# A change to a kernel

A Trainium2 kernel in Tile for eight cores. Each change is traced through the code before it is run; then its result is given, and at the end why.

## The inputs

From the reference program:

~~~python
D_MODEL = 1024
BATCH = 1
SEQ = 256
DEPTH = 2
HEAD_DIM = 64
N_MIXERS = 2
MOBA_HEADS = 16
MOBA_BLOCK = 256
MOBA_TOPK = 3
MOBA_Q_CHUNK = 32
DIL_GROUPS = ((128, 1), (512, 4), (2048, 16))
DIL_HEADS_PER_GROUP = 4
DIL_HEADS = DIL_HEADS_PER_GROUP * len(DIL_GROUPS)
DIL_BLOCK = 128
D_FF = 4 * D_MODEL
ROPE_THETA = 10000.0
LN_EPS = 1e-5
DEEPNORM_ALPHA = (2.0 * DEPTH) ** 0.25
DEEPNORM_BETA = (8.0 * DEPTH) ** -0.25
N_LAYERS_A = (DEPTH + N_MIXERS - 1) // N_MIXERS
N_LAYERS_B = DEPTH // N_MIXERS
kernel_name = "hybrid_moba_dilated_sqrelu_deepnorm"
_drawn_inputs = setup_float32
def setup_float32(seed: int = 0) -> dict:
    key = jax.random.key(0)
    ks = jax.random.split(key, 12)
    f32 = jnp.float32
    moba_w = MOBA_HEADS * HEAD_DIM
    dil_w = DIL_HEADS * HEAD_DIM
    x = jax.random.normal(ks[0], (BATCH, SEQ, D_MODEL), f32)
    moba_w_qkv = jax.random.normal(ks[1], (N_LAYERS_A, D_MODEL, 3 * moba_w), f32) * D_MODEL ** -0.5
    moba_w_o = jax.random.normal(ks[2], (N_LAYERS_A, moba_w, D_MODEL), f32) * (moba_w ** -0.5 * DEEPNORM_BETA)
    dil_w_qkv = jax.random.normal(ks[3], (N_LAYERS_B, D_MODEL, 3 * dil_w), f32) * D_MODEL ** -0.5
    dil_w_o = jax.random.normal(ks[4], (N_LAYERS_B, dil_w, D_MODEL), f32) * (dil_w ** -0.5 * DEEPNORM_BETA)
    mlp_w_in = jax.random.normal(ks[5], (DEPTH, D_MODEL, D_FF), f32) * D_MODEL ** -0.5
    mlp_w_out = jax.random.normal(ks[6], (DEPTH, D_FF, D_MODEL), f32) * (D_FF ** -0.5 * DEEPNORM_BETA)
    ln_mix_g = 1.0 + 0.02 * jax.random.normal(ks[7], (DEPTH, D_MODEL), f32)
    ln_mix_b = 0.02 * jax.random.normal(ks[8], (DEPTH, D_MODEL), f32)
    ln_mlp_g = 1.0 + 0.02 * jax.random.normal(ks[9], (DEPTH, D_MODEL), f32)
    ln_mlp_b = 0.02 * jax.random.normal(ks[10], (DEPTH, D_MODEL), f32)
    return {"x": x, "moba_w_qkv": moba_w_qkv, "moba_w_o": moba_w_o,
            "dil_w_qkv": dil_w_qkv, "dil_w_o": dil_w_o,
            "mlp_w_in": mlp_w_in, "mlp_w_out": mlp_w_out,
            "ln_mix_g": ln_mix_g, "ln_mix_b": ln_mix_b,
            "ln_mlp_g": ln_mlp_g, "ln_mlp_b": ln_mlp_b}
def setup_float32(seed=0):
    import zlib
    import numpy as np
    out = dict(_drawn_inputs(seed))
    spreads = {}
    factors = {}
    for name, (base, spread) in spreads.items():
        noise = np.random.default_rng([zlib.crc32(name.encode()), seed]).standard_normal(out[name].shape)
        drawn = base * np.exp(spread * noise) if base else spread * noise
        out[name] = __import__('jax').numpy.asarray(drawn.astype(out[name].dtype))
    for name, factor in factors.items():
        out[name] = (out[name] * factor).astype(out[name].dtype)
    return out
def setup_inputs():
    return {k: jnp.asarray(v).astype(jnp.bfloat16) for k, v in setup_float32(0).items()}
~~~

## The kernel

This version passes the check below. Parts that the changes do not touch are left out, as marked.

~~~python
import numpy as np
import ml_dtypes
import concourse.bass as bass
from concourse import mybir
BF = mybir.dt.bfloat16
F32 = mybir.dt.float32
ACT = mybir.ActivationFunctionType
ALU = mybir.AluOpType
AX = mybir.AxisListType
ALPHA = float((2.0 * 2) ** 0.25)
EPS = 1e-5
NEG = -1.0e30
D = 1024
def input_shard_spec():
    m = ("core_a", "core_b", "hbm")
    return {
        "mlp_w_in": (None, None, m),
        "mlp_w_out": (None, m, None),
    }
def _tables():
    inv = 1.0 / (10000.0 ** (np.arange(0, 64, 2, dtype=np.float32) / 64))
    ang = np.arange(256, dtype=np.float32)[:, None] * inv[None, :]
    cos, sin = np.cos(ang).T, np.sin(ang).T
    ident = np.eye(128)
# ... lines 25 to 38 left out
    blk = np.where(p[:, None] % 32 == p[None, :] % 32, 1.0 / D, 0.0).astype(np.float32)
    sel = np.where(np.arange(4)[:, None] == p[None, :] // 32, 1.0, 0.0).astype(ml_dtypes.bfloat16)
    return tabs, cs, mb, blk, sel
def kernel(tc, ins, outs):
# ... lines 43 to 45 left out
    PE, DV, SC, SP = nc.tensor, nc.vector, nc.scalar, nc.sync
# ... lines 47 to 50 left out
    blk_d = nc.inline_tensor(blk_np, name="blk")
    sel_d = nc.inline_tensor(sel_np, name="sel")
    ET = mybir.EngineType
# ... lines 54 to 57 left out
    ):
        uid = [0]
        def T(shape, dt=BF, name=None):
            uid[0] += 1
            return sb.tile(shape, dt, name=f"{name or 't'}{uid[0]}")
        def PS(bank, shape, dt=F32, name="p"):
            uid[0] += 1
            return pp.tile(shape, dt, name=f"{name}{uid[0]}", offset=2048 * bank)
        def gate(later, earlier):
            tc.add_manual_dep(
                later.ins, earlier.ins.name,
                mybir.DependencyInfo(mybir.DependencyClass.Sync, mybir.DependencyReason.DATA),
                reason="pace the load behind an exchange",
            )
        zero = T([128, 512], BF, "zero")
        DV.memset(zero[:], 0.0)
        scratch = PS(7, [128, 512])
        def warm(n, cols=512):
            for _ in range(n):
                PE.matmul(scratch[:, 0:cols], lhsT=zero[:, 0:128], rhs=zero[:, 0:cols], start=True, stop=True)
        tabs = T([128, 256], BF, "tabs")
        xs = T([128, 2, D], BF, "x")
        SP.dma_start(out=xs[:, 0, :], in_=x[0, 0:128, :])
        SC.dma_start(out=tabs[:], in_=tabs_d[:, :])
        SC.dma_start(out=xs[:, 1, :], in_=x[0, 128:256, :])
        cs = T([32, 512], BF, "cs")
        SC.dma_start(out=cs[:], in_=cs_d[:, :])
        pid = SP.partition_id()
        SC.preload_act_table_set("natural_log_exp_and_others")
        ident, tri = tabs[:, 0:128], tabs[:, 128:256]
        perm_t = T([128, 128], BF, "perm")
        perm = perm_t[:]
        rope = T([128, 512], BF, "rope")
        cosT, sinT = rope[:, 0:256], rope[:, 256:512]
        wqkv = ins["moba_w_qkv"][0].rearrange("(k p) f -> p k f", p=128)
        wA = []
        for t in (1, 0, 2):
            w = T([128, 8, 128], BF, "wA")
            for ks in ([slice(0, 4), slice(4, 8)] if t == 0 else [slice(0, 8)]):
                SP.dma_start(out=w[:, ks, :], in_=wqkv[:, ks, bass.ds(pid * 128 + 1024 * t, 128)])
            wA.append(w)
        wk, wq, wv = wA
        hx = T([128, 256], BF, "hx")
        SP.dma_start(
            out=hx[:],
            in_=x[0].rearrange("(t s) (c j) -> s c t j", s=8, c=4)[bass.ds(pid, 1)].rearrange("s c t j -> (s c) t j"),
        )
        sel = T([128, 128], BF, "sel")
        pc = T([128, 4, 2, 256], BF, "pc")
        nc.gpsimd.memset(sel[:], 0.0)
        nc.gpsimd.memset(pc[:], 0.0)
        nc.gpsimd.dma_start(out=sel[0:4, :], in_=sel_d[:, :])
        for i, nm in enumerate(("ln_mix_g", "ln_mix_b", "ln_mlp_g", "ln_mlp_b")):
            nc.gpsimd.dma_start(out=pc[0:4, i, :, :], in_=ins[nm].rearrange("l (c j) -> c l j", c=4))
        blk = T([128, 128], F32, "blk")
        woA = T([128, 8, D], BF, "woA")
        wo_v = ins["moba_w_o"][0].rearrange("(k p) f -> p k f", p=128)
        for i in range(4):
            SP.dma_start(out=woA[:, 2 * i:2 * i + 2, :], in_=wo_v[:, 2 * i:2 * i + 2, :])
        win = [T([128, 8, 512], BF, "win") for _ in range(2)]
        wout = [T([128, 4, D], BF, "wout") for _ in range(2)]
        def load_win(l, after, fs=(0, 1), parts=(0, 1)):
            v = ins["mlp_w_in"][l].rearrange("(k p) f -> p k f", p=128)
            for f in fs:
                for i in parts:
                    sl = slice(f + 4 * i, f + 4 * i + 3, 2)
                    d = SP.dma_start(out=win[l][:, sl, :], in_=v[:, sl, :])
                    gate(d, after)
        def load_wout(l, after, lo=0, hi=4):
            v = ins["mlp_w_out"][l].rearrange("(k p) f -> p k f", p=128)
            for i in range(lo, hi):
                d = SP.dma_start(out=wout[l][:, i, :], in_=v[:, i, :])
                gate(d, after)
        hi64 = (pid // 2) * 64
        half = pid % 2
        dqkv = ins["dil_w_qkv"][0].rearrange("(k p) f -> p k f", p=128)
        wB = T([128, 8, 9, 64], BF, "wB")
        WORD = [(1, 0), (1, 1), (0, 0), (0, 1), (1, 2), (0, 2), (2, 0), (2, 1), (2, 2)]
        def load_wB(lo, hi, after):
            for pos in range(lo, hi):
                t, g = WORD[pos]
                d = SP.dma_start(out=wB[:, :, pos, :], in_=dqkv[:, :, bass.ds(hi64 + 768 * t + 256 * g, 64)])
                gate(d, after)
        mb = T([128, 768], BF, "mb")
        woB1 = T([128, 4, D], BF, "woB1")
        woB2 = T([128, 2, D], BF, "woB2")
        dwo = ins["dil_w_o"][0].rearrange("(g h d) f -> g d h f", g=3, h=4)
        def load_B(after):
            load_win(1, after, (0,))
            SP.dma_start(out=woB1[0:64, :, :], in_=dwo[0])
            SP.dma_start(out=woB1[64:128, :, :], in_=dwo[1])
            for b_ in range(2):
                SP.dma_start(out=woB2[64 * b_:64 * b_ + 64, :, :], in_=dwo[2][:, b_::2, :])
        oA_s, oA_r = T([128, 8, 32], BF, "oAs"), T([128, 8, 32], BF, "oAr")
        oB_s, oB_r = T([128, 8, 2, 16], BF, "oBs"), T([128, 2, 8, 16], BF, "oBr")
        hT_s = [[T([128, 4, 32], BF, "hTs") for _ in range(2)] for _ in range(3)]
        hT_r = [[T([128, 2, 8, 32], BF, "hTr") for _ in range(4)] for _ in range(3)]
        pt_s = [[T([128, 8, 64], BF, "pts") for _ in range(4)] for _ in range(2)]
        pt_r = [[T([128, 8, 64], BF, "ptr") for _ in range(4)] for _ in range(2)]
        y_s, y_r = T([128, 256], BF, "ys"), T([32, 8, D], BF, "yr")
        rT_s = [T([128, 32], BF, "rTs") for _ in range(3)]
        rT_r = [T([128, 8, 32], BF, "rTr") for _ in range(3)]
        shared = [oA_r, oB_r, y_r] + sum(hT_r, []) + sum(pt_r, []) + rT_r
        NS = 25
        G = [list(range(8))]
        with tc.collective(replica_groups=G, shared_outs=[t[:] for t in shared], sems=NS) as cc:
            sem_i = [0]
            def xch2(pairs, pat):
                sem = cc.sems[sem_i[0]]
                sem_i[0] += 1
                kw = dict(rearrange=pat) if pat.split("->")[0].count("S") else dict(repeat=pat)
                inc = sum(cc.remote_dma_broadcast_einops(d, s_, remote_sem=sem, **kw) for d, s_ in pairs)
                cc.wait_inc(sem, inc, acquire=[d for d, _ in pairs])
            def xch(dst, src, pat):
                dst, src = (t[:] if not isinstance(t, bass.AP) else t for t in (dst, src))
                s = cc.sems[sem_i[0]]
                sem_i[0] += 1
                kw = dict(rearrange=pat) if pat.split("->")[0].count("S") else dict(repeat=pat)
                inc = cc.remote_dma_broadcast_einops(dst, src, remote_sem=s, **kw)
                cc.wait_inc(s, inc, acquire=[dst])
            warm(5)
            gbc = T([128, 3, 8, 32], BF, "gbc")
            DV.memset(gbc[:], 0.0)
# ... lines 181 to 190 left out
            sc_ = T([32, 2, 4, 32], BF, "ropesel")
            id32 = ident[0:32, 0:32]
            for b_ in range(4):
                DV.tensor_copy(sc_[:, 0, b_, :], id32)
                DV.tensor_scalar_mul(sc_[:, 1, b_, :], id32, 1.0 if b_ % 2 else -1.0)
            xT = T([128, 8, 256], BF, "xT")
            for t in range(2):
                for i, cp in enumerate((SC.copy, DV.tensor_copy)):
                    p = PS(2 * t + i, [128, 4, 128], BF)
                    for k in range(4):
                        PE.transpose(p[:, k, :], xs[:, t, 512 * i + 128 * k:512 * i + 128 * k + 128], ident)
                    cp(xT[:, 4 * i:4 * i + 4, 128 * t:128 * t + 128], p[:])
            p = PS(6, [128, 512])
            for i in range(2):
                PE.matmul(p[:, 256 * i:256 * i + 256], lhsT=sc_[:, i].rearrange("p b k -> p (b k)"), rhs=cs[:, 256 * i:256 * i + 256], start=True, stop=True)
            SC.copy(rope[:], p[:])
            pv_ = lambda ap: ap.rearrange("p (a b f) -> p a b f", b=2, f=32)
            for b_ in range(2):
                DV.tensor_copy(pv_(perm)[:, :, b_, :], pv_(ident)[:, :, 1 - b_, :])
            def proj(p, w):
                for k in range(8):
                    PE.matmul(p[:], lhsT=w[:, k, :], rhs=xT[:, k, :], start=(k == 0), stop=(k == 7))
            pK, pQ = PS(4, [128, 256]), PS(5, [128, 256])
            pKp, pQp = PS(6, [128, 256]), PS(0, [128, 256])
            rawk, rawq = T([128, 256], BF, "rawk"), T([128, 256], BF, "rawq")
            qr = T([128, 256], BF, "qr")
            proj(pK, wk)
            SC.copy(rawk[:], pK[:])
            warm(1)
            proj(pQ, wq)
            SC.activation(rawq[:], pQ[:], ACT.Copy, scale=0.125)
            PE.matmul(pKp[:], lhsT=perm, rhs=rawk[:], start=True, stop=True)
            tri3 = T([128, 384], BF, "tri3")
            DV.memset(tri3[:, 128:256], 0.0)
            DV.tensor_copy(tri3[:, 0:128], tri)
            DV.tensor_copy(tri3[:, 256:384], tri)
            SA = [[PS(2 + 2 * t + h, [128, 128 + 128 * t]) for h in range(2)] for t in range(2)]
            PE.matmul(pQp[:], lhsT=perm, rhs=rawq[:], start=True, stop=True)
            for t in range(2):
                for h in range(2):
                    PE.matmul(SA[t][h][:], lhsT=ident, rhs=tri3[:, 128 * t:128 + 256 * t], start=True, stop=False)
            def rot(dst, raw, pp_, cos, sin, t=None):
                rows, n = raw.shape[0], raw.shape[1]
                t1, t2 = T([rows, n], BF, "t1"), T([rows, n], BF, "t2")
                DV.tensor_mul(t1[:], raw, cos)
                DV.tensor_mul(t2[:], pp_, sin)
                if dst is not None:
                    DV.tensor_add(dst, t1[:], t2[:])
                return t1, t2
            kparts = rot(None, rawk[:], pKp[:], cosT, sinT)
            rot(qr[:], rawq[:], pQp[:], cosT, sinT)
            warm(2)
            for t in range(2):
                for h in range(2):
                    r0 = 64 * h
                    for i, kp in enumerate(kparts):
                        PE.matmul(SA[t][h][:], lhsT=qr[r0:r0 + 64, 128 * t:128 * t + 128], rhs=kp[r0:r0 + 64, 0:128 + 128 * t], start=False, stop=(i == 1), tile_position=(r0, 0))
            vA = T([128, 2, 128], BF, "vA")
            pV = PS(1, [128, 2, 128])
# ... lines 250 to 253 left out
            P_ = T([128, 2, 384], BF, "P")
            for t, (a, b) in enumerate(((0, 128), (128, 384))):
                for h in range(2):
                    DV.tensor_reduce(nm[:, h, t:t + 1], SA[t][h][:], axis=AX.X, op=ALU.max, negate=True)
                    SC.activation(P_[:, h, a:b], SA[t][h][:], ACT.Exp, bias=nm[:, h, t:t + 1])
            SC.copy(vA[:], pV[:])
            PTp = [PS(6, [128, 2, 128], BF), PS(0, [128, 2, 128], BF), PS(1, [128, 2, 128], BF)]
            PT = T([128, 6, 128], BF, "PT")
            Zp, Op = [PS(2, [128, 128]), PS(4, [128, 128])], [PS(3, [128, 128]), PS(5, [128, 128])]
            for h in range(2):
                PE.transpose(PTp[0][:, h, :], P_[:, h, 0:128], ident)
            DV.tensor_copy(PT[:, 0:2, :], PTp[0][:])
            warm(1)
            for h in range(2):
                for j in range(2):
                    PE.transpose(PTp[1 + h][:, j, :], P_[:, h, 128 + 128 * j:256 + 128 * j], ident)
                DV.tensor_copy(PT[:, 2 + 2 * h:4 + 2 * h, :], PTp[1 + h][:])
            par = T([128, 4, 2, 256], BF, "par")
            rZ = T([128, 256], F32, "rZ")
            oA_v = oA_s[:].rearrange("p s (h i) -> p h i s", h=2)
            for t in range(2):
                for dst, is_z in ((Zp[t], True), (Op[t], False)):
                    for h in range(2):
                        r0 = 64 * h
                        for j in range(t + 1):
                            blk_i = h if t == 0 else 2 + 2 * h + j
                            lt = ones[:, 0:64] if is_z else vA[:, j, r0:r0 + 64]
                            PE.matmul(dst[r0:r0 + 64, :], lhsT=lt, rhs=PT[:, blk_i, :], start=(j == 0), stop=(j == t), tile_position=(0, r0))
                cs_ = slice(128 * t, 128 * t + 128)
                SC.activation(rZ[:, cs_], Zp[t][:], ACT.Ln)
            for t in range(2):
                cs_ = slice(128 * t, 128 * t + 128)
                SC.activation(rZ[:, cs_], rZ[:, cs_], ACT.Exp, scale=-1.0)
                lastA = DV.tensor_mul(
                    oA_v[:, t], Op[t][:].rearrange("p (i s) -> p i s", s=8), rZ[:, cs_].rearrange("p (i s) -> p i s", s=8)
                )
            xch(oA_r, oA_s, "R p S f -> S p R f")
            for i in range(4):
                p = PS((6, 0, 1, 2)[i], [128, 512])
                PE.matmul(p[:], lhsT=sel[:], rhs=pc[:, i, :, :].rearrange("c l j -> c (l j)"), start=True, stop=True)
                SC.copy(par[:, i, :, :].rearrange("p l j -> p (l j)"), p[:])
            LN_ID = ((0, 0), (1, 0), (0, 1))
            gp = PS(4, [128, 3, 2, 2, 4])
            for n, (kind, li) in enumerate(LN_ID):
                for q in range(2):
                    for f in range(2):
                        PE.matmul(gp[:, n, q, f, :], lhsT=pc[:, 2 * kind + q, li, 128 * f:128 * f + 128], rhs=ident[:, 0:4], start=True, stop=True)
            warm(1)
            load_win(0, lastA)
            aI = T([128, 2, 128], BF, "aI")
            a_hi = float(np.float32(ALPHA).astype(ml_dtypes.bfloat16))
            DV.tensor_scalar_mul(aI[:, 0, :], ident, a_hi)
            DV.tensor_scalar_mul(aI[:, 1, :], ident, ALPHA - a_hi)
            col = T([128, 32], F32, "col")
            DV.tensor_reduce(col[:], ident.rearrange("p (c t) -> p t c", c=4), axis=AX.X, op=ALU.add)
            for c in range(4):
                DV.tensor_scalar_mul(blk[:, 32 * c:32 * c + 32], col[:], 1.0 / D)
            half_v = DV.partition_id() % 2
            half_s = SC.partition_id() % 2
            cosB, sinB = T([128, 256], BF, "cB"), T([128, 256], BF, "sB")
            cosq, sinq = T([128, 128], BF, "cq"), T([128, 128], BF, "sq")
            for d, s_ in ((cosB, cosT), (sinB, sinT)):
                DV.tensor_copy(d[:].rearrange("p (r t) -> p r t", r=8), s_.rearrange("p (t r) -> p r t", r=8))
            for d, s_ in ((cosq, cosT), (sinq, sinT)):
                DV.tensor_copy(d[:].rearrange("p (r i) -> p r i", r=8), s_[:, bass.ds(half_v * 128, 128)].rearrange("p (i r) -> p r i", r=8))
            for n in range(3):
                DV.tensor_copy(gbc[:, n, :, 0:2].rearrange("p (c f) q -> p c f q", f=2), gp[:, n].rearrange("p q f c -> p c f q"))
            ecol, emat = T([128, 1], BF, "ecol"), T([128, 128], BF, "emat")
            DV.tensor_add(ecol[:], ident[:, 2:3], ident[:, 3:4])
            DV.tensor_copy(emat[:], ecol[:].to_broadcast([128, 128]))
            def residual(zs, hprev, first=True):
                for f in range(2):
                    for i in range(2):
                        PE.matmul(zs[f][:], lhsT=aI[:, i, :], rhs=hprev[:, 128 * f:128 * f + 128], start=(first and i == 0), stop=(not first and i == 1))
            def stats_mm(p, st):
                for f in range(2):
                    PE.matmul(p, lhsT=blk[:], rhs=st[:, f, :], start=(f == 0), stop=(f == 1))
            gn, b_out = T([128, 256], BF, "gn"), par[:, 3, 1, :]
            DV.tensor_scalar_mul(gn[:], par[:, 2, 1, :], -1.0)
            class Out:
                def __init__(self, zs, mean_bank, sq_bank):
                    self.zs = zs
                    self.zg = T([128, 256], F32, "zg")
                    self.S, self.Q = T([128, 2], F32, "S"), T([128, 2], F32, "Q")
                    self.junk = T([128, 2, 128], BF, "junk")
                    self.mean, self.sq = PS(mean_bank, [128, 1])[:], PS(sq_bank, [128, 1])[:]
                def stats(self, f):
                    fs = slice(128 * f, 128 * f + 128)
                    DV.tensor_reduce(self.S[:, f:f + 1], self.zs[f][:], axis=AX.X, op=ALU.add)
                    SC.activation(self.junk[:, f, :], self.zs[f][:], ACT.Square, accum_out=self.Q[:, f:f + 1])
                    DV.tensor_mul(self.zg[:, fs], self.zs[f][:], gn[:, fs])
                def finish(self, eps_ap, dst):
                    sd, b, rs = (T([128, 1], F32, "lnsc") for _ in range(3))
                    for f in range(2):
                        for p, c in ((self.mean, self.S), (self.sq, self.Q)):
                            PE.matmul(p, lhsT=blk[:], rhs=c[:, f:f + 1], start=(f == 0), stop=(f == 1))
                    DV.scalar_tensor_tensor(b[:], self.mean, self.mean, eps_ap, ALU.mult, ALU.subtract, reverse1=True)
                    SC.activation(sd[:], self.sq, ACT.Sqrt, bias=b[:])
                    t1 = T([128, 256], F32, "lt1")
                    DV.scalar_tensor_tensor(t1[:], gn[:], self.mean, self.zg[:], ALU.mult, ALU.subtract)
                    DV.reciprocal(rs[:], sd[:])
                    DV.scalar_tensor_tensor(dst, t1[:], rs[:], b_out, ALU.mult, ALU.add)
            class Fold:
                def __init__(self, n, zs, st_bank, t_banks, eps_ap):
                    self.n, self.zs, self.st_bank = n, zs, st_bank
                    kind, li = LN_ID[n]
                    self.g, self.b = par[:, 2 * kind, li, :], par[:, 2 * kind + 1, li, :]
                    st = T([128, 2, 2], F32, "st")
                    junk = T([128, 2, 128], BF, "junk")
                    zg = T([128, 256], BF, "zg")
                    tp = [PS(b_, [128, 128], BF) for b_ in t_banks]
                    def S(f):
                        DV.tensor_reduce(st[:, f, 0:1], zs[f][:], axis=AX.X, op=ALU.add)
                    def Q(f):
                        SC.activation(junk[:, f, :], zs[f][:], ACT.Square, accum_out=st[:, f, 1:2])
                    def Z(f):
                        fs = slice(128 * f, 128 * f + 128)
                        DV.tensor_mul(zg[:, fs], zs[f][:], self.g[:, fs])
                        PE.transpose(tp[f][:], zg[:, fs], ident)
                    def send(f):
                        e = (SC.copy if f == 0 else DV.tensor_copy)(hT_s[n][f][:].rearrange("p c t -> p (c t)"), tp[f][:])
                        pairs = [(hT_r[n][2 * f + cp][:], hT_s[n][f][:, 2 * cp:2 * cp + 2, :]) for cp in range(2)]
                        for p_ in ([pairs] if f else [pairs[:1], pairs[1:]]):
                            xch2(p_, "R p c t -> S p c R t")
                        return e
                    self.st, self.eps_ap = st, eps_ap
                    def first():
                        Z(0)
                        S(0)
                        send(0)
                        Q(0)
                    def second():
                        Z(1)
                        S(1)
                        Q(1)
                        self.sent = send(1)
                    def both():
                        Z(0)
                        Z(1)
                        send(0)
                        Q(0)
                        S(1)
                        S(0)
                        Q(1)
                        self.sent = send(1)
                    self.first, self.second, self.both = first, second, both
                def scalars(self, want_rs):
# ... lines 401 to 416 left out
                    self.nv, self.nm, self.rs = nv, nm_, rs
                def rows(self, bank):
                    n = self.n
                    p = scratch[:, 0:32] if bank is None else PS(bank, [128, 32])[:]
                    PE.matmul(p, lhsT=sTx[n][0:32].rearrange("t c q -> t (c q)"), rhs=ident[0:32, 0:32], start=True, stop=True)
                    e = DV.tensor_copy(rT_s[n][:], p)
                    xch(rT_r[n], rT_s[n], "R p t -> S p R t")
                    return e
                def centred(self):
                    self.t1 = T([128, 256], F32, "ct")
                    for f in range(2):
                        fs = slice(128 * f, 128 * f + 128)
                        DV.scalar_tensor_tensor(self.t1[:, fs], self.zs[f][:], self.nm[:], self.g[:, fs], ALU.add, ALU.mult)
                def h(self, dt):
                    h = T([128, 256], dt, "h")
                    DV.scalar_tensor_tensor(h[:], self.t1[:], self.rs[:], self.b, ALU.mult, ALU.add)
                    return h
            def uv_mm(n, p, w, ks, r):
                for i, k in enumerate(ks):
                    PE.matmul(p[32 * i:32 * i + 32, :], lhsT=gbc[:, n, k, :], rhs=w[:, k, :], start=(r == 0), stop=(r == 1), tile_position=(0, 32 * i))
            def hT_chunk(n, k):
                c, f = k // 2, k % 2
                return hT_r[n][2 * f + c // 2][:, c % 2, :, :].rearrange("p r t -> p (r t)")
            KF = [[0, 2, 4, 6], [1, 3, 5, 7]]
            zA = [PS(3, [128, 128]), PS(5, [128, 128])]
            for R in range(8):
                for f in range(2):
                    for c in range(4):
                        PE.matmul(zA[f][32 * c:32 * c + 32, :], lhsT=oA_r[:, R, :], rhs=woA[:, R, 256 * c + 128 * f:256 * c + 128 * f + 128], start=(R == 0), stop=False, tile_position=(0, 32 * c))
            residual(zA, hx[:], False)
            warm(2)
            def mlp_uv(l, n, bank):
                uvp = PS(bank, [128, 512])
                uv_mm(n, uvp, win[l], KF[0], 0)
                return uvp, lambda: uv_mm(n, uvp, win[l], KF[1], 1)
            def mlp_fold(l, F, rows_bank, uvp, after_rows=None, after_p=None, nxt=None, late_uv=None, gap=None):
                n = F.n
                uvs = T([128, 512], BF, "uvs")
                F.scalars(False)
                if late_uv:
                    late_uv()
                SC.copy(uvs[:], uvp[:])
                if not nxt:
                    SC.preload_act_table_set("sqrt_and_others")
                a = T([128, 4, 256], BF, "a")
                up = [PS(b_, [128, 256]) for b_ in (0, 1, 2, 6)]
                def up_mm(j, k):
                    PE.matmul(up[j][:], lhsT=win[l][:, k, 128 * j:128 * j + 128], rhs=hT_chunk(n, k), start=(k == 0), stop=False)
                for k in (0, 2):
                    for j in range(4):
                        up_mm(j, k)
                ge = F.rows(rows_bank)
                F.centred()
                for j in range(4):
# ... lines 471 to 476 left out
                DV.tensor_scalar(ve[:], F.nv[:], -1.0, F.eps_ap, ALU.mult, ALU.add)
                DV.tensor_scalar_mul(va[:], ve[:], ALPHA)
                DV.tensor_scalar(epn[:], ve[:], ve[:], EPS, ALU.mult, ALU.mult)
                h32 = F.h(F32)
                hs = T([128, 2, 256], BF, "hs")
                DV.tensor_scalar_mul(hs[:, 0, :], h32[:], va[:])
                DV.scalar_tensor_tensor(hs[:, 1, :], h32[:], va[:], hs[:, 0, :], ALU.mult, ALU.subtract)
                rows = rT_r[n][:].rearrange("p r t -> p (r t)")
                for j in range(4):
                    for k in KF[1]:
                        up_mm(j, k)
                    PE.matmul(up[j][:], lhsT=uvs[:, 128 * j:128 * j + 128], rhs=rows, start=False, stop=True)
                    r = T([128, 256], F32, "r")
                    SC.activation(r[:], up[j][:], ACT.Relu)
                    DV.tensor_mul(a[:, j, :], r[:], r[:])
                po = [[PS(b_, [128, 256]) for b_ in bb] for bb in ((4, 5), (3, 0), (6, 4), (5, 3))]
                def mm_out(qs, js, cis=(0, 1)):
                    for j in js:
                        for q in qs:
                            f, cp = q // 2, q % 2
                            for ci in cis:
                                m = 2 * (2 * cp + ci) + f
                                PE.matmul(po[q][ci][:], lhsT=wout[l][:, j, 128 * m:128 * m + 128], rhs=a[:, j, :], start=(j == 0), stop=(j == 3))
                def piece(q):
                    dv = pt_s[l][q][:].rearrange("p s (c t) -> p c s t", c=2)
                    s8_ = lambda ap: ap.rearrange("p (s t) -> p s t", s=8)
                    r = DV.tensor_copy(dv[:, 0], s8_(po[q][0][:]))
                    SC.copy(dv[:, 1], s8_(po[q][1][:]))
                    xch(pt_r[l][q], pt_s[l][q], "R p S f -> S p R f")
                    if after_p:
                        after_p(q, r)
                mm_out([0, 1], range(3))
                for q in range(2):
                    mm_out([q], [3])
                    piece(q)
                zs = [PS(1, [128, 128]), PS(2, [128, 128])]
                for q in range(2, 4):
                    for ci in range(2):
                        mm_out([q], range(4), (ci,))
                    piece(q)
                for f in range(2):
                    for i in range(2):
                        PE.matmul(zs[f][:], lhsT=ident, rhs=hs[:, i, 128 * f:128 * f + 128], start=(i == 0), stop=False)
                G_ = Fold(nxt, zs, 0, (6, 4), epn[:]) if nxt else Out(zs, 0, 7)
                for f in range(2):
                    for cp in range(2):
                        if f == 1 and cp == 0 and nxt:
                            warm(1)
                            G_.first()
                        for R in range(8):
                            PE.matmul(zs[f][64 * cp:64 * cp + 64, :], lhsT=pt_r[l][2 * f + cp][:, R, :], rhs=ident, start=False, stop=(R == 7), tile_position=(0, 64 * cp))
                    if not nxt:
                        G_.stats(f)
                if gap:
                    G_.gap = gap()
                if nxt:
                    G_.second()
                    return G_
                return G_, epn
            F0 = Fold(0, zA, None, (6, 1), epst[:])
            F0.both()
            load_wout(0, F0.sent, 0, 1)
            pre, late = mlp_uv(0, 0, 4)
            def rows0(ge):
                load_wout(0, ge, 1, 4)
                load_wB(0, 4, ge)
            wBf = wB[:].rearrange("p k b f -> p k (b f)")
            uvk, uvv = T([128, 384], BF, "uvk"), T([128, 192], BF, "uvv")
            def gap0():
                uvp1 = PS(5, [128, 384])
                for r in range(2):
                    uv_mm(1, uvp1, wBf[:, :, 0:384], KF[r], r)
                return uvp1
            F1 = mlp_fold(0, F0, None, pre, rows0, lambda q, i: load_wB(*((4, 5), (5, 6), (6, 6), (6, 7))[q], i), nxt=1, late_uv=late, gap=gap0)
            load_wB(7, 8, F1.sent)
            SP.dma_start(
                out=mb[:],
                in_=mb_d[:, :, :, :].rearrange("h q g k -> h q (g k)")[bass.ds(half, 1)].rearrange("h q k -> (h q) k"),
            )
            pk = [PS(b_, [128, 256]) for b_ in (6, 4, 0)]
            pv = [PS(1 + t, [128, 192]) for t in range(2)]
            uvp2 = PS(6, [128, 192])
            def kqproj(i, ks):
                for k in ks:
                    PE.matmul(pk[i][:], lhsT=wBf[:, k, 128 * i:128 * i + 128], rhs=hT_chunk(1, k), start=(k == 0), stop=False)
            rows1 = rT_r[1][:].rearrange("p r t -> p (r t)")
            def kqfin(i):
                PE.matmul(pk[i][:], lhsT=uvk[:, 128 * i:128 * i + 128], rhs=rows1, start=False, stop=True)
            def vmm(t, ks):
                for k in ks:
                    PE.matmul(pv[t][:], lhsT=hT_chunk(1, k)[:, 128 * t:128 * t + 128], rhs=wBf[:, k, 384:576], start=(k == 0), stop=False)
            kqproj(0, KF[0][0:2])
            F1.scalars(True)
            SC.copy(uvk[:], F1.gap[:])
            kqproj(0, KF[0][2:])
            kqproj(1, KF[0])
# ... lines 573 to 594 left out
            SG = [SB01[:, 0:256], SB01[:, 512:768], SB2[:]]
# ... lines 596 to 653 left out
            PB = T([128, 3, 256], BF, "PB")
            PTB = T([128, 3, 2, 128], BF, "PTB")
# ... lines 656 to 658 left out
            OB, ZB = PS(3, [128, 2, 128]), PS(1, [128, 128])
# ... lines 660 to 707 left out
            PIECES = [(0, 0, 4), (1, 0, 2), (1, 2, 4)]
            for i, c0, c1 in PIECES:
# ... lines 710 to 713 left out
                for c in range(c0, c1):
                    frm = slice(32 * c + 16 * i, 32 * c + 16 * i + 16)
                    inc += cc.remote_dma_broadcast_einops(y_r[to, :, 256 * c:256 * c + 256], y_s[frm], remote_sem=s_y, repeat="R p f -> S p R f")
                cc.wait_inc(s_y, inc, acquire=[y_r[to, :, 256 * c0:256 * c1]])
        ov = out[0].rearrange("(t r) f -> t r f", r=8)
        for i, c0, c1 in PIECES:
# ... lines 720 to 725 left out
~~~

## The check

Each version is built for the chip and then run in the instruction-level simulator with its race detector on. The run must end, and the outputs must be finite and agree with the reference within bounds. A version can fail by a data race, a semaphore race, a deadlock, NaN or inf, wrong values, a read of memory that it has not written, or a refusal by the build. The simulator fills memory that was never written with NaN and refuses most reads of bytes that still belong to an earlier tile. Tile gives a tile its slot at its first write; tiles of one tag take their slots in the order in which the code first writes them, while other ready work may be reordered; a deadlock over slots is found when the kernel is built. The race detector takes semaphore waits and drains, with what follows from them, as order. Queue order serves between TensorE's matmuls and transposes, except in the row-tile case below; on another engine it does not order a compute instruction's write after an earlier compute instruction's read, whatever the distance. It also counts as data races, when nothing orders them, two engines on one PSUM bank and 32-partition quadrant, reads included; two matmuls from different row tiles of one tiling mode into one bank and quadrant; and two Pool instructions in which different Q7 cores both read or both write the same 16 partitions, the cores being counted from each operand's start partition. A wait on an engine's compute instruction covers its earlier compute instructions. Most reads of SBUF or PSUM bytes last written under another tensor's name are refused, padding included.

## Change 1, to the kernel above

~~~diff
--- before.py
+++ after.py
@@ -110,10 +110,8 @@
         for i, nm in enumerate(("ln_mix_g", "ln_mix_b", "ln_mlp_g", "ln_mlp_b")):
             nc.gpsimd.dma_start(out=pc[0:4, i, :, :], in_=ins[nm].rearrange("l (c j) -> c l j", c=4))
         blk = T([128, 128], F32, "blk")
-        woA = T([128, 8, D], BF, "woA")
-        wo_v = ins["moba_w_o"][0].rearrange("(k p) f -> p k f", p=128)
-        for i in range(4):
-            SP.dma_start(out=woA[:, 2 * i:2 * i + 2, :], in_=wo_v[:, 2 * i:2 * i + 2, :])
+        woA = T([128, D], BF, "woA")
+        SP.dma_start(out=woA[:], in_=ins["moba_w_o"][0][bass.ds(pid * 128, 128), :])
         win = [T([128, 8, 512], BF, "win") for _ in range(2)]
         wout = [T([128, 4, D], BF, "wout") for _ in range(2)]
         def load_win(l, after, fs=(0, 1), parts=(0, 1)):
@@ -122,12 +120,16 @@
                 for i in parts:
                     sl = slice(f + 4 * i, f + 4 * i + 3, 2)
                     d = SP.dma_start(out=win[l][:, sl, :], in_=v[:, sl, :])
-                    gate(d, after)
+                    if after is not None:
+                        gate(d, after)
         def load_wout(l, after, lo=0, hi=4):
             v = ins["mlp_w_out"][l].rearrange("(k p) f -> p k f", p=128)
             for i in range(lo, hi):
                 d = SP.dma_start(out=wout[l][:, i, :], in_=v[:, i, :])
-                gate(d, after)
+                if after is not None:
+                    gate(d, after)
+        load_win(0, None)
+        load_wout(0, None, 0, 3)
         hi64 = (pid // 2) * 64
         half = pid % 2
         dqkv = ins["dil_w_qkv"][0].rearrange("(k p) f -> p k f", p=128)
@@ -148,16 +150,16 @@
             SP.dma_start(out=woB1[64:128, :, :], in_=dwo[1])
             for b_ in range(2):
                 SP.dma_start(out=woB2[64 * b_:64 * b_ + 64, :, :], in_=dwo[2][:, b_::2, :])
-        oA_s, oA_r = T([128, 8, 32], BF, "oAs"), T([128, 8, 32], BF, "oAr")
+        oA = T([128, 8, 32], BF, "oA")
         oB_s, oB_r = T([128, 8, 2, 16], BF, "oBs"), T([128, 2, 8, 16], BF, "oBr")
         hT_s = [[T([128, 4, 32], BF, "hTs") for _ in range(2)] for _ in range(3)]
         hT_r = [[T([128, 2, 8, 32], BF, "hTr") for _ in range(4)] for _ in range(3)]
-        pt_s = [[T([128, 8, 64], BF, "pts") for _ in range(4)] for _ in range(2)]
-        pt_r = [[T([128, 8, 64], BF, "ptr") for _ in range(4)] for _ in range(2)]
+        pt_s = [[T([128, 8, 64], BF, "pts") for _ in range(4)] for _ in range(3)]
+        pt_r = [[T([128, 8, 64], BF, "ptr") for _ in range(4)] for _ in range(3)]
         y_s, y_r = T([128, 256], BF, "ys"), T([32, 8, D], BF, "yr")
         rT_s = [T([128, 32], BF, "rTs") for _ in range(3)]
         rT_r = [T([128, 8, 32], BF, "rTr") for _ in range(3)]
-        shared = [oA_r, oB_r, y_r] + sum(hT_r, []) + sum(pt_r, []) + rT_r
+        shared = [oB_r, y_r] + sum(hT_r, []) + sum(pt_r, []) + rT_r
         NS = 25
         G = [list(range(8))]
         with tc.collective(replica_groups=G, shared_outs=[t[:] for t in shared], sems=NS) as cc:
@@ -207,6 +209,14 @@
             pv_ = lambda ap: ap.rearrange("p (a b f) -> p a b f", b=2, f=32)
             for b_ in range(2):
                 DV.tensor_copy(pv_(perm)[:, :, b_, :], pv_(ident)[:, :, 1 - b_, :])
+            aI = T([128, 2, 128], BF, "aI")
+            a_hi = float(np.float32(ALPHA).astype(ml_dtypes.bfloat16))
+            DV.tensor_scalar_mul(aI[:, 0, :], ident, a_hi)
+            DV.tensor_scalar_mul(aI[:, 1, :], ident, ALPHA - a_hi)
+            col = T([128, 32], F32, "col")
+            DV.tensor_reduce(col[:], ident.rearrange("p (c t) -> p t c", c=4), axis=AX.X, op=ALU.add)
+            for c in range(4):
+                DV.tensor_scalar_mul(blk[:, 32 * c:32 * c + 32], col[:], 1.0 / D)
             def proj(p, w):
                 for k in range(8):
                     PE.matmul(p[:], lhsT=w[:, k, :], rhs=xT[:, k, :], start=(k == 0), stop=(k == 7))
@@ -239,7 +249,13 @@
                 return t1, t2
             kparts = rot(None, rawk[:], pKp[:], cosT, sinT)
             rot(qr[:], rawq[:], pQp[:], cosT, sinT)
-            warm(2)
+            par = T([128, 4, 2, 256], BF, "par")
+            def par_in(i, bank):
+                p = PS(bank, [128, 512])
+                PE.matmul(p[:], lhsT=sel[:], rhs=pc[:, i, :, :].rearrange("c l j -> c (l j)"), start=True, stop=True)
+                SC.copy(par[:, i, :, :].rearrange("p l j -> p (l j)"), p[:])
+            warm(1)
+            par_in(0, 1)
             for t in range(2):
                 for h in range(2):
                     r0 = 64 * h
@@ -268,9 +284,8 @@
                 for j in range(2):
                     PE.transpose(PTp[1 + h][:, j, :], P_[:, h, 128 + 128 * j:256 + 128 * j], ident)
                 DV.tensor_copy(PT[:, 2 + 2 * h:4 + 2 * h, :], PTp[1 + h][:])
-            par = T([128, 4, 2, 256], BF, "par")
             rZ = T([128, 256], F32, "rZ")
-            oA_v = oA_s[:].rearrange("p s (h i) -> p h i s", h=2)
+            oA_v = oA[:].rearrange("p s (h i) -> p h i s", h=2)
             for t in range(2):
                 for dst, is_z in ((Zp[t], True), (Op[t], False)):
                     for h in range(2):
@@ -287,40 +302,15 @@
                 lastA = DV.tensor_mul(
                     oA_v[:, t], Op[t][:].rearrange("p (i s) -> p i s", s=8), rZ[:, cs_].rearrange("p (i s) -> p i s", s=8)
                 )
-            xch(oA_r, oA_s, "R p S f -> S p R f")
-            for i in range(4):
-                p = PS((6, 0, 1, 2)[i], [128, 512])
-                PE.matmul(p[:], lhsT=sel[:], rhs=pc[:, i, :, :].rearrange("c l j -> c (l j)"), start=True, stop=True)
-                SC.copy(par[:, i, :, :].rearrange("p l j -> p (l j)"), p[:])
             LN_ID = ((0, 0), (1, 0), (0, 1))
             gp = PS(4, [128, 3, 2, 2, 4])
             for n, (kind, li) in enumerate(LN_ID):
                 for q in range(2):
                     for f in range(2):
                         PE.matmul(gp[:, n, q, f, :], lhsT=pc[:, 2 * kind + q, li, 128 * f:128 * f + 128], rhs=ident[:, 0:4], start=True, stop=True)
-            warm(1)
-            load_win(0, lastA)
-            aI = T([128, 2, 128], BF, "aI")
-            a_hi = float(np.float32(ALPHA).astype(ml_dtypes.bfloat16))
-            DV.tensor_scalar_mul(aI[:, 0, :], ident, a_hi)
-            DV.tensor_scalar_mul(aI[:, 1, :], ident, ALPHA - a_hi)
-            col = T([128, 32], F32, "col")
-            DV.tensor_reduce(col[:], ident.rearrange("p (c t) -> p t c", c=4), axis=AX.X, op=ALU.add)
-            for c in range(4):
-                DV.tensor_scalar_mul(blk[:, 32 * c:32 * c + 32], col[:], 1.0 / D)
-            half_v = DV.partition_id() % 2
-            half_s = SC.partition_id() % 2
-            cosB, sinB = T([128, 256], BF, "cB"), T([128, 256], BF, "sB")
-            cosq, sinq = T([128, 128], BF, "cq"), T([128, 128], BF, "sq")
-            for d, s_ in ((cosB, cosT), (sinB, sinT)):
-                DV.tensor_copy(d[:].rearrange("p (r t) -> p r t", r=8), s_.rearrange("p (t r) -> p r t", r=8))
-            for d, s_ in ((cosq, cosT), (sinq, sinT)):
-                DV.tensor_copy(d[:].rearrange("p (r i) -> p r i", r=8), s_[:, bass.ds(half_v * 128, 128)].rearrange("p (i r) -> p r i", r=8))
+            par_in(1, 2)
             for n in range(3):
                 DV.tensor_copy(gbc[:, n, :, 0:2].rearrange("p (c f) q -> p c f q", f=2), gp[:, n].rearrange("p q f c -> p c f q"))
-            ecol, emat = T([128, 1], BF, "ecol"), T([128, 128], BF, "emat")
-            DV.tensor_add(ecol[:], ident[:, 2:3], ident[:, 3:4])
-            DV.tensor_copy(emat[:], ecol[:].to_broadcast([128, 128]))
             def residual(zs, hprev, first=True):
                 for f in range(2):
                     for i in range(2):
@@ -328,8 +318,6 @@
             def stats_mm(p, st):
                 for f in range(2):
                     PE.matmul(p, lhsT=blk[:], rhs=st[:, f, :], start=(f == 0), stop=(f == 1))
-            gn, b_out = T([128, 256], BF, "gn"), par[:, 3, 1, :]
-            DV.tensor_scalar_mul(gn[:], par[:, 2, 1, :], -1.0)
             class Out:
                 def __init__(self, zs, mean_bank, sq_bank):
                     self.zs = zs
@@ -439,12 +427,20 @@
                 return hT_r[n][2 * f + c // 2][:, c % 2, :, :].rearrange("p r t -> p (r t)")
             KF = [[0, 2, 4, 6], [1, 3, 5, 7]]
             zA = [PS(3, [128, 128]), PS(5, [128, 128])]
-            for R in range(8):
-                for f in range(2):
-                    for c in range(4):
-                        PE.matmul(zA[f][32 * c:32 * c + 32, :], lhsT=oA_r[:, R, :], rhs=woA[:, R, 256 * c + 128 * f:256 * c + 128 * f + 128], start=(R == 0), stop=False, tile_position=(0, 32 * c))
-            residual(zA, hx[:], False)
-            warm(2)
+            def piece(l, po, q, after_p=None):
+                dv = pt_s[l][q][:].rearrange("p s (c t) -> p c s t", c=2)
+                s8_ = lambda ap: ap.rearrange("p (s t) -> p s t", s=8)
+                r = DV.tensor_copy(dv[:, 0], s8_(po[q][0][:]))
+                SC.copy(dv[:, 1], s8_(po[q][1][:]))
+                if q:
+                    xch2([(pt_r[l][i][:], pt_s[l][i][:]) for i in ((0, 1) if q == 1 else (q,))], "R p S f -> S p R f")
+                if after_p:
+                    after_p(q, r)
+                return r
+            def sum_pieces(l, zs, f, cps=(0, 1)):
+                for cp in cps:
+                    for R in range(8):
+                        PE.matmul(zs[f][64 * cp:64 * cp + 64, :], lhsT=pt_r[l][2 * f + cp][:, R, :], rhs=ident, start=False, stop=(R == 7), tile_position=(0, 64 * cp))
             def mlp_uv(l, n, bank):
                 uvp = PS(bank, [128, 512])
                 uv_mm(n, uvp, win[l], KF[0], 0)
@@ -497,23 +493,15 @@
                             for ci in cis:
                                 m = 2 * (2 * cp + ci) + f
                                 PE.matmul(po[q][ci][:], lhsT=wout[l][:, j, 128 * m:128 * m + 128], rhs=a[:, j, :], start=(j == 0), stop=(j == 3))
-                def piece(q):
-                    dv = pt_s[l][q][:].rearrange("p s (c t) -> p c s t", c=2)
-                    s8_ = lambda ap: ap.rearrange("p (s t) -> p s t", s=8)
-                    r = DV.tensor_copy(dv[:, 0], s8_(po[q][0][:]))
-                    SC.copy(dv[:, 1], s8_(po[q][1][:]))
-                    xch(pt_r[l][q], pt_s[l][q], "R p S f -> S p R f")
-                    if after_p:
-                        after_p(q, r)
                 mm_out([0, 1], range(3))
                 for q in range(2):
                     mm_out([q], [3])
-                    piece(q)
+                    piece(l, po, q, after_p)
                 zs = [PS(1, [128, 128]), PS(2, [128, 128])]
                 for q in range(2, 4):
                     for ci in range(2):
                         mm_out([q], range(4), (ci,))
-                    piece(q)
+                    piece(l, po, q, after_p)
                 for f in range(2):
                     for i in range(2):
                         PE.matmul(zs[f][:], lhsT=ident, rhs=hs[:, i, 128 * f:128 * f + 128], start=(i == 0), stop=False)
@@ -523,8 +511,7 @@
                         if f == 1 and cp == 0 and nxt:
                             warm(1)
                             G_.first()
-                        for R in range(8):
-                            PE.matmul(zs[f][64 * cp:64 * cp + 64, :], lhsT=pt_r[l][2 * f + cp][:, R, :], rhs=ident, start=False, stop=(R == 7), tile_position=(0, 64 * cp))
+                        sum_pieces(l, zs, f, (cp,))
                     if not nxt:
                         G_.stats(f)
                 if gap:
@@ -533,12 +520,41 @@
                     G_.second()
                     return G_
                 return G_, epn
+            poA = [[PS(b_, [128, 256]) for b_ in bb] for bb in ((6, 0), (1, 2), (7, 6), (0, 1))]
+            oAf = oA[:].rearrange("p s t -> p (s t)")
+            for q in range(4):
+                f, cp = q // 2, q % 2
+                for ci in range(2):
+                    m = 2 * (2 * cp + ci) + f
+                    PE.matmul(poA[q][ci][:], lhsT=woA[:, 128 * m:128 * m + 128], rhs=oAf, start=True, stop=True)
+                sentA = piece(2, poA, q)
+                if q == 2:
+                    pre, late = mlp_uv(0, 0, 4)
+            late()
+            residual(zA, hx[:])
             F0 = Fold(0, zA, None, (6, 1), epst[:])
-            F0.both()
-            load_wout(0, F0.sent, 0, 1)
-            pre, late = mlp_uv(0, 0, 4)
+            load_wout(0, sentA, 3, 4)
+            par_in(2, 2)
+            par_in(3, 0)
+            warm(1)
+            sum_pieces(2, zA, 0)
+            F0.first()
+            sum_pieces(2, zA, 1)
+            F0.second()
+            half_v = DV.partition_id() % 2
+            half_s = SC.partition_id() % 2
+            cosB, sinB = T([128, 256], BF, "cB"), T([128, 256], BF, "sB")
+            cosq, sinq = T([128, 128], BF, "cq"), T([128, 128], BF, "sq")
+            for d, s_ in ((cosB, cosT), (sinB, sinT)):
+                DV.tensor_copy(d[:].rearrange("p (r t) -> p r t", r=8), s_.rearrange("p (t r) -> p r t", r=8))
+            for d, s_ in ((cosq, cosT), (sinq, sinT)):
+                DV.tensor_copy(d[:].rearrange("p (r i) -> p r i", r=8), s_[:, bass.ds(half_v * 128, 128)].rearrange("p (i r) -> p r i", r=8))
+            ecol, emat = T([128, 1], BF, "ecol"), T([128, 128], BF, "emat")
+            DV.tensor_add(ecol[:], ident[:, 2:3], ident[:, 3:4])
+            DV.tensor_copy(emat[:], ecol[:].to_broadcast([128, 128]))
+            gn, b_out = T([128, 256], BF, "gn"), par[:, 3, 1, :]
+            DV.tensor_scalar_mul(gn[:], par[:, 2, 1, :], -1.0)
             def rows0(ge):
-                load_wout(0, ge, 1, 4)
                 load_wB(0, 4, ge)
             wBf = wB[:].rearrange("p k b f -> p k (b f)")
             uvk, uvv = T([128, 384], BF, "uvk"), T([128, 192], BF, "uvv")
@@ -547,7 +563,7 @@
                 for r in range(2):
                     uv_mm(1, uvp1, wBf[:, :, 0:384], KF[r], r)
                 return uvp1
-            F1 = mlp_fold(0, F0, None, pre, rows0, lambda q, i: load_wB(*((4, 5), (5, 6), (6, 6), (6, 7))[q], i), nxt=1, late_uv=late, gap=gap0)
+            F1 = mlp_fold(0, F0, None, pre, rows0, lambda q, i: load_wB(*((4, 5), (5, 6), (6, 6), (6, 7))[q], i), nxt=1, gap=gap0)
             load_wB(7, 8, F1.sent)
             SP.dma_start(
                 out=mb[:],
~~~

### Trace

1. Diff in order.
 - `woA` shrinks to `[128, 1024]`, one SP load of rows `pid * 128`.
 - `load_win`/`load_wout` accept `after=None`; `load_win(0, None)` and `load_wout(0, None, 0, 3)` run early.
 - `oA_s`/`oA_r` become one `oA`; `pt_s`/`pt_r` grow to 3 rows of 4; `shared` loses `oA_r`.
 - `aI`, `col`, `blk` move before `proj`.
 - `par_in(i, bank)`: calls (0,1), (1,2), (2,2), (3,0).
 - The `oA` exchange goes; `cosB`, `emat`, `gn` and others move later.
 - `piece` takes `l, po, q`, pairing q=0 and q=1 on one semaphore; `sum_pieces` is new.
 - `poA` takes banks (6,0), (1,2), (7,6), (0,1); `mlp_uv(0,0,4)` and `late()` run before `F0`.
 - `F0.both()` becomes `first()`, `second()`.

2. Does the semaphore count still fit `NS = 25`? Before: oA 1, folds 3×3 = 9, rows 3, pieces 2×4 = 8, oB 1, y 3, which gives 25 if the unprinted attention takes one for oB and y one per piece. After: 0 + 9 + 3 + 3×3 + 1 + 3 = 25. Per layer, q=0 sends nothing, q=1 sends two pairs under one semaphore with one `wait_inc` on their summed increments, and q=2, q=3 send one each. Each semaphore is used once. The count closes exactly.

3. Is the arithmetic of the new projection right? `oA[p, s, 16t+i]` holds token 128t+8i+s for this core's 128 head rows, and `woA` holds rows `pid*128..+127` of the output weight, the same two heads as `wqkv` columns `pid * 128`. For q=3: f=1, cp=1, ci=0 gives m=5, features 640..767, that is chunk c=2, half f=1. `piece` lays it as `[p, s, (c t)]`; the exchange delivers 8 sources R; `sum_pieces` multiplies `pt_r[2][3][:, R, :]` (128×64) by `ident` into `zA[1][64:128]`, whose rows 64..95 are chunk 2. `residual` uses the same chunk layout through `hx`. For q=0: m=0 and 2, chunks 0 and 1, rows 0..63. Values agree.

4. Are the `zA` accumulation flags sound? `residual(zA, hx[:])` has first=True: i=0 starts, i=1 neither. The Trainium skill says a start clears bits over the bank and written quadrants, and later matmuls without it add where bits are set. All 128 partitions and 128 columns are written, so `sum_pieces` adds. The `tile_position` values (0, 0) and (0, 64) are column tiles of one row tile. Nothing wrong.

5. Does the early `mlp_uv` read `hT`? `uv_mm` takes `lhsT=gbc[:, n, k, :]` and `rhs=w[:, k, :]`, here `win[0]`, loaded at the top. `gbc` is memset and then filled from `gp` before. `gp` in bank 4 is read out by `DV.tensor_copy` before `uvp` in bank 4 is first written. `uvp` stays live until `SC.copy(uvs[:], uvp[:])`; nothing printed in between names bank 4. Closed.

6. Who writes moved names first? `aI` and `col` read `ident` from `tabs`, loaded at the start. `Fold 0` reads `par[:, 0]` and `par[:, 1]`, written by `par_in(0,1)` and `par_in(1,2)`. `gn` reads `par[:, 2]` and follows `par_in(2, 2)`. `wout[0]` j=0..2 load early and j=3 through `gate(d, sentA)`, where `sentA` is the returned DV copy. `half_v`, `cosB`, `emat` have no printed reader before their new place; unprinted lines do not enter. All written first.

7. Space: `woA` drops 14 KiB per partition, the pt tiles add 8 × 1 KiB, and one oA tile of 512 bytes goes. SBUF use falls.

8. Bank lifetimes outside bank 7. `par_in(0, 1)`: bank 1's transposes are copied out earlier, and SC reads it before `pV`. `poA[0]` in 6, 0 replaces `PTp` tiles already copied. `poA[1][1]` in bank 2 follows `par_in(1,2)`. `poA[2][1]` in 6 follows the DV/SC copies of q=0; `poA[3]` in 0, 1 follows the copies of q=0 and q=1. `par_in(2,2)` follows the q=1 copy and `par_in(3,0)` the q=3 copy. F0's `tp` in 6, 1 follow q=2 and q=3. Each earlier tile's last access comes before the next tile's first write, so releases happen in time.

9. Bank 7: `scratch = PS(7, [128, 512])` is one tile, first written by `warm(5)`, filling the whole bank. `poA[2][0]` is `PS(7, [128, 256])`, another tile at the same offset. Is `scratch` dead by then? Its printed users after `poA[2]`: `warm(1)` before `sum_pieces(2, zA, 0)`; `warm(1)` in `mlp_fold` when `nxt`; and `F.rows(rows_bank)` with `rows_bank` None for F0, giving `p = scratch[:, 0:32]`. So `scratch` lives well past `poA[2]`. Its release depends on all its accessors, and a tile takes its place at its first write.

10. Following that: the first `poA[2][0]` matmul waits until `scratch` is released. The release waits for F0's `rows` matmul and its DV copy. That matmul reads `sTx[0]`, derived from F0's statistics over `zA`; `zA` needs `sum_pieces(2, zA, 1)`, which reads `pt_r[2][2]`, filled from `pt_s[2][2]`, which `piece(2, poA, 2)` copies from `poA[2][0]`. The cycle closes without any unseen line beyond the pool's opening. Does the old kernel ever do likewise? `Out(zs, 0, 7)` also places a tile in bank 7, but no printed scratch use follows it: `warm(1)` there runs only under `nxt`, and `rows` comes before it. So that one waits on a release that arrives.

11. What could undo the finding? If an explicit offset let two live tiles alias, with order kept only by overlap, `rows` would rewrite its 32 columns under `scratch` before reading them, and the run would go through. The pool's opening lines are left out, so this stays open.

12. Weighing: semaphores, layout, flags, moved names and the other banks close. The remaining fault is `poA[2][0]` in bank 7 while `scratch` is still to be used. Under the release rule it is met on every schedule, when the kernel is built. The forecast is a slot deadlock, with doubt only about how fixed offsets are handled.

Verdict before the run: it deadlocks (chance of passing: 42 in 100).

### Result

The version deadlocked.

~~~text
concourse.bass_interp.DeadlockException: Deadlock detected!
Tile p132_431 (needed by I-446, InstMatmult from kernel.py::529) is waiting for a slot of tag 'offset=14336 bytes=2048 bufs=1 align_bytes=32' of pool 'ps' (bufs=1); all of that tag's slots are held by p2_104.
If the tiles on a line above must be live at the same time, raise bufs= for their tag or give some of them another tag.
If tiles on the same bytes must be live at the same time, give one of them other bytes, for example with offset= or a larger ring window.
Core 0, ins I-447, InstMatmult from kernel.py::529 deadlocked waiting for instruction I-446, InstMatmult from kernel.py::529 to start in instruction I-447
Core 0, ins I-448, InstTensorCopy from kernel.py::433 deadlocked waiting for instruction I-446, InstMatmult from kernel.py::529 to complete in instruction I-448
Core 0, ins I-449, InstTensorCopy from kernel.py::434 deadlocked waiting for instruction I-447, InstMatmult from kernel.py::529 to complete in instruction I-449
Core 0, ins I-450, InstRemoteDMABroadcastHostgenTriggerAnt from kernel.py::171 deadlocked waiting for instruction I-449, InstTensorCopy from kernel.py::434 to complete in instruction I-450
Core 0, ins I-450, InstRemoteDMABroadcastHostgenTriggerAnt from kernel.py::171 deadlocked waiting for instruction I-448, InstTensorCopy from kernel.py::433 to complete in instruction I-450
Core 0, ins I-451, InstRemoteWaitInc from kernel.py::172 deadlocked waiting for instruction I-450, InstRemoteDMABroadcastHostgenTriggerAnt from kernel.py::171 to complete in instruction I-451
Core 0, ins I-453, InstMatmult from kernel.py::424 deadlocked waiting for instruction I-447, InstMatmult from kernel.py::529 to start in instruction I-453
Core 0, ins I-454, InstMatmult from kernel.py::424 deadlocked waiting for instruction I-453, InstMatmult from kernel.py::424 to start in instruction I-454
[cut]
~~~

## Trying a fix

Steps 9 and 10 found it. In the message p132_431 is the tile of poA[2][0], p2_104 is scratch, offset=14336 is bank 7 with bufs=1, and I-446 is the blocked matmul. The repair tried takes another bank: bank 3 is idle between Op[0]'s last read and zA[0]'s first write.

~~~diff
--- before.py
+++ after.py
@@ -521,5 +521,5 @@
                     return G_
                 return G_, epn
-            poA = [[PS(b_, [128, 256]) for b_ in bb] for bb in ((6, 0), (1, 2), (7, 6), (0, 1))]
+            poA = [[PS(b_, [128, 256]) for b_ in bb] for bb in ((6, 0), (1, 2), (3, 6), (0, 1))]
             oAf = oA[:].rearrange("p s t -> p (s t)")
             for q in range(4):
~~~

Bank 3 last held Op[0], whose read produces the oA that the new matmul needs. residual writes zA[0] after the q=2 copy in code order, so no wait points backwards, and scratch keeps bank 7. The semaphore count stays at 25. zA is declared before poA, but first writes decide the slot. The main risks are left-out lines and a race or rounding fault behind the deadlock. Chance of passing: 84 in 100.

The patched version passed the check.

The passing run confirms that with `poA[2][0]` in bank 3 every wait is met and the results stay within bounds; the patched version was not run on a chip. The patch cures the fault. It gives up one freedom: `residual` cannot start on `zA[0]` until the q=2 DV copy has read bank 3.

## Why change 1 failed

The rule is in the message and in Tile's description: with `bufs=1`, a slot at one offset goes to a new tile only after the old tile's last access. Before the change, the printed lines took bank 7 a second time only in `Out(zs, 0, 7)`, with no printed `scratch` use after it, so that release always came.

On a chip. The build stops while the instructions are being ordered, so no program exists and nothing reaches a chip.

The trace in hindsight. Steps 9 and 10 decided it, and step 10's route through `rows` is valid. The message does not show which later access held the slot; the `warm(1)` before `sum_pieces(2, zA, 0)` suffices on its own only if Tile does not move it ahead of the blocked matmul.

One claim is too strong: step 10 says that the cycle closes without any unseen line beyond the pool's opening, but `sTx`, which links `rows` to the statistics, is written only in left-out lines. Step 11's doubt is settled: a fixed offset is a slot with `bufs=1`, not an alias. Step 2's split of the 25 rested on left-out lines (one semaphore for the `oB` exchange, one per y piece); the pass of the patched version shows only that the kernel needs no more than 25.

To carry over. When a change puts a new tile at a fixed PSUM offset, list every later use of the tile already there, helpers such as `warm` and default-bank branches included; one use that cannot run before the new tile's first write deadlocks the build.
